# A change to a kernel

A Trainium2 kernel in Tile. Each change is traced through the code before it is run; then its result is given, and at the end why.

## The inputs

From the reference program:

~~~python
D_MODEL = 1024
BATCH = 1
SEQ = 256
DEPTH = 1
D_A = D_MODEL // 2
GMLP_GROUPS = 4
GMLP_CHUNK = 128
D_B = D_MODEL // 2
CONV_WIDTH = 31
HEAD_DIM = 64
N_HEADS = D_MODEL // 128
D_C = N_HEADS * HEAD_DIM
MOBA_BLOCK = 256
MOBA_TOPK = 3
Q_CHUNK = 128
N_BRANCH = 3
D_BRANCH = 512
W_IN_COLS = 3 * D_A + 3 * D_B + 4 * D_C + N_BRANCH * D_MODEL
ALPHA = (2 * DEPTH) ** 0.25
BETA = (8 * DEPTH) ** -0.25
LN_EPS = 1e-5
kernel_name = "hybrid_gmlp_conformer_moba_deepnorm"
_first_inputs = setup_inputs
_narrow_inputs = setup_inputs
_drawn_inputs = setup_inputs
def setup_inputs(seed: int = 0) -> dict:
    key = jax.random.key(seed)
    ks = jax.random.split(key, 16)
    f32 = jnp.float32
    cg_t = GMLP_CHUNK
    return {
        "x": jax.random.normal(ks[0], (BATCH, SEQ, D_MODEL), f32),
        "w_in": jax.random.normal(ks[1], (DEPTH, D_MODEL, W_IN_COLS), f32) * D_MODEL ** -0.5,
        "sg_w": jax.random.normal(ks[2], (DEPTH, GMLP_GROUPS, cg_t, cg_t), f32) * cg_t ** -0.5,
        "sg_b": 1.0 + 0.01 * jax.random.normal(ks[3], (DEPTH, GMLP_GROUPS, cg_t), f32),
        "v_ln_g": 1.0 + 0.02 * jax.random.normal(ks[4], (DEPTH, D_A), f32),
        "v_ln_b": 0.02 * jax.random.normal(ks[5], (DEPTH, D_A), f32),
        "conv_w": jax.random.normal(ks[6], (DEPTH, CONV_WIDTH, D_B), f32) * CONV_WIDTH ** -0.5,
        "conv_b": 0.02 * jax.random.normal(ks[7], (DEPTH, D_B), f32),
        "cv_ln_g": 1.0 + 0.02 * jax.random.normal(ks[8], (DEPTH, D_B), f32),
        "cv_ln_b": 0.02 * jax.random.normal(ks[9], (DEPTH, D_B), f32),
        "w_branch": jax.random.normal(ks[10], (DEPTH, N_BRANCH, D_BRANCH, D_MODEL), f32) * (D_BRANCH ** -0.5) * BETA,
        "w_out": jax.random.normal(ks[11], (DEPTH, D_MODEL, D_MODEL), f32) * (D_MODEL ** -0.5) * BETA,
        "ln_g": 1.0 + 0.02 * jax.random.normal(ks[12], (DEPTH, D_MODEL), f32),
        "ln_b": 0.02 * jax.random.normal(ks[13], (DEPTH, D_MODEL), f32),
    }
def setup_inputs(seed=0):
    import zlib
    import numpy as np
    out = dict(_first_inputs(seed))
    spreads = {}
    factors = {'sg_b': 8.0,
     'v_ln_g': 8.0,
     'v_ln_b': 8.0,
     'conv_b': 8.0,
     'cv_ln_g': 8.0,
     'cv_ln_b': 8.0,
     'ln_g': 2.886,
     'ln_b': 2.747}
    for name, (base, spread) in spreads.items():
        noise = np.random.default_rng([zlib.crc32(name.encode()), seed]).standard_normal(out[name].shape)
        drawn = base * np.exp(spread * noise) if base else spread * noise
        out[name] = jnp.asarray(drawn.astype(out[name].dtype))
    for name, factor in factors.items():
        out[name] = (out[name] * factor).astype(out[name].dtype)
    return out
def setup_inputs(seed=0):
    out = dict(_narrow_inputs(seed))
    wider = {'sg_b': 12.0,
     'v_ln_g': 9.47,
     'v_ln_b': 8.46,
     'cv_ln_g': 8.6,
     'cv_ln_b': 8.63,
     'ln_g': 3.24,
     'ln_b': 3.25}
    for name, times in wider.items():
        mean = out[name].mean()
        out[name] = (mean + times * (out[name] - mean)).astype(out[name].dtype)
    return out
def setup_inputs(seed=0):
    import zlib
    import numpy as np
    out = dict(_drawn_inputs(seed))
    spreads = {}
    factors = {}
    for name, (base, spread) in spreads.items():
        noise = np.random.default_rng([zlib.crc32(name.encode()), seed]).standard_normal(out[name].shape)
        drawn = base * np.exp(spread * noise) if base else spread * noise
        out[name] = jnp.asarray(drawn.astype(out[name].dtype))
    for name, factor in factors.items():
        out[name] = (out[name] * factor).astype(out[name].dtype)
    return out
~~~

## The kernel

This version passes the check below.

~~~python
from contextlib import ExitStack
import concourse.bass as bass
import concourse.tile as tile
from concourse import mybir
from concourse.masks import make_identity
from concourse._compat import with_exitstack
F32 = mybir.dt.float32
F32R = mybir.dt.float32r
BF16 = mybir.dt.bfloat16
AF = mybir.ActivationFunctionType
ALU = mybir.AluOpType
AX = mybir.AxisListType
P = 128
S = 256
D = 1024
KD = D // P
DA = 512
G = 4
H = 8
HD = 64
TAPS = 31
NCH = 4
EPS = 1e-5
ALPHA = 2.0 ** 0.25
BIG = 3.0e38
DIST = 384
WARM = 14
MIDDLE, LATE = slice(512, 704), slice(704, 1024)
CONV = 2
SPLITS = {2: 4, 3: 4, 38: 2, 39: 2, 40: 4, 41: 4}
A_U, A_V, A_G, B_VAL, B_GLU, B_G, C_Q, C_K, C_V, C_G, MERGE = [DA * i for i in range(11)]
PLAN = [
    ("tok", "a_v", A_V), ("ch", "b_glu", B_GLU), ("ch", "b_val", B_VAL), ("ch", "c_q", C_Q),
    ("ch", "c_k", C_K), ("tok", "c_v", C_V), ("tok", "a_u", A_U), ("tok", "a_g", A_G),
    ("ch", "c_g", C_G), ("ch", "b_g", B_G),
    ("tok", "m0a", MERGE), ("tok", "m0b", MERGE + 512), ("br", "br0", 0),
    ("tok", "m2a", MERGE + 2 * D), ("tok", "m2b", MERGE + 2 * D + 512), ("br", "br2", 2),
    ("tok", "m1a", MERGE + D), ("tok", "m1b", MERGE + D + 512), ("br", "br1", 1),
    ("out", "out", 0), ("out", "out", 512),
]
NW = 2 * len(PLAN)
def lay_out_weights(np, w_in, w_branch, w_out):
    parts = []
    for kind, _, c in PLAN:
        for half in range(2):
            if kind == "tok":
                a = w_in[512 * half:512 * (half + 1), c:c + 512].reshape(4, P, 1, 512)
            elif kind == "ch":
                a = w_in[:, c + 256 * half:c + 256 * (half + 1)].reshape(8, P, 2, P)
            elif kind == "br":
                a = w_branch[c][:, 512 * half:512 * (half + 1)].reshape(4, P, 1, 512)
            else:
                a = w_out[512 * half:512 * (half + 1), c:c + 512].reshape(4, P, 1, 512)
            parts.append(a.transpose(1, 2, 0, 3).reshape(P, 2048))
    return np.stack(parts)
@with_exitstack
def hybrid_kernel(ctx: ExitStack, tc: tile.TileContext, xt, x, wts, sgw, chan, rows, out):
    nc = tc.nc
    const = ctx.enter_context(tc.tile_pool(name="const", bufs=1))
    wp = ctx.enter_context(tc.tile_pool(name="wp", bufs=4))
    big = ctx.enter_context(tc.tile_pool(name="big", bufs=19))
    work = ctx.enter_context(tc.tile_pool(name="work", bufs=2))
    mm_ps = ctx.enter_context(tc.tile_pool(name="mm_ps", bufs=4, space=bass.MemoryType.PSUM))
    aux_ps = ctx.enter_context(tc.tile_pool(name="aux_ps", bufs=4, space=bass.MemoryType.PSUM))
    def one(shape, name, dt=F32):
        return const.tile(shape, dt, name=name)
    def four(shape, name, dt=F32):
        return big.tile([P, *shape], dt, name=name, tag="four")
    def steps(n, pieces):
        return [slice(n // pieces * i, n // pieces * (i + 1)) for i in range(pieces)]
    def split(hi, lo, src):
        nc.scalar.copy(hi, src)
        nc.vector.tensor_tensor(lo, src, hi.bitcast(F32), op=ALU.subtract)
    def mm3(o, s, m, start, stop):
        nc.tensor.matmul(o, s[0], m[0], start=start, stop=False)
        nc.tensor.matmul(o, s[0], m[1], start=False, stop=False)
        nc.tensor.matmul(o, s[1], m[0], start=False, stop=stop)
    xh = [four([4, S], f"xh{n}", F32R) for n in range(2)]
    xl = [four([4, S], f"xl{n}", F32R) for n in range(2)]
    raws, his, los = {}, {}, {}
    def load(i, pieces=1):
        raws[i] = wp.tile([P, 2048], F32, name="raw", bufs=3)
        for w in steps(2048, pieces):
            nc.sync.dma_start(raws[i][:, w], wts[i][:, w])
    def split_w(i, pieces=1):
        his[i] = wp.tile([P, 2048], F32R, name="hi")
        los[i] = wp.tile([P, 2048], F32R, name="lo")
        for w in steps(2048, pieces):
            split(his[i][:, w], los[i][:, w], raws[i][:, w])
    idle = one([P, S], "idle", BF16)
    nc.vector.memset(idle, 0.0)
    spare = aux_ps.tile([P, 512], F32, name="aux")
    for _ in range(WARM):
        nc.tensor.matmul(spare[:, 0:S], idle[:, 0:P], idle, start=True, stop=True)
    xr = [four([4, S], f"xr{n}") for n in range(2)]
    for i in range(2):
        raws[i] = wp.tile([P, 2048], F32, name="raw", bufs=3)
        his[i] = wp.tile([P, 2048], F32R, name="hi")
        los[i] = wp.tile([P, 2048], F32R, name="lo")
    for k in range(KD):
        q, kk = divmod(k, 4)
        w = slice(512 * kk, 512 * (kk + 1))
        nc.sync.dma_start(xr[q][:, kk], xt[:, k])
        for n in steps(512, 2 if k == 0 else 1):
            w = slice(512 * kk + n.start, 512 * kk + n.stop)
            nc.sync.dma_start(raws[q][:, w], wts[q][:, w])
    load(2, 2)
    for k in range(KD):
        q, kk = divmod(k, 4)
        w = slice(512 * kk, 512 * (kk + 1))
        with tc.manual_schedule(engines={mybir.EngineType.Activation, mybir.EngineType.DVE}):
            split(xh[q][:, kk], xl[q][:, kk], xr[q][:, kk])
            for n in steps(512, 2 if k == 0 else 1):
                w = slice(512 * kk + n.start, 512 * kk + n.stop)
                split(his[q][:, w], los[q][:, w], raws[q][:, w])
    load(3, 2)
    ident = one([P, P], "ident")
    make_identity(nc, ident)
    ch = one([P, NCH, TAPS + 4], "ch")
    sg_raw = one([P, G, P], "sg_raw")
    vec = four([2, DA], "vec")
    nc.sync.dma_start(vec.rearrange("p a d -> p (a d)"), rows[0:1024].partition_broadcast(P))
    vg, vb = vec[:, 0], vec[:, 1]
    nhalf = one([P, 2], "nhalf")
    nc.gpsimd.memset(nhalf, -0.5)
    ones = one([P, P], "ones")
    nc.gpsimd.memset(ones, 1.0 / DA)
    dist = one([P, DIST], "dist")
    nc.gpsimd.iota(dist[:, 0:P], pattern=[[-1, P]], base=0, channel_multiplier=1,
                   allow_small_or_imprecise_dtypes=True)
    nc.gpsimd.iota(dist[:, P:], pattern=[[-1, S]], base=P, channel_multiplier=1,
                   allow_small_or_imprecise_dtypes=True)
    nc.gpsimd.affine_select(out=dist[:, 0:P], in_=dist[:, 0:P], compare_op=ALU.is_ge, fill=BIG,
                            base=0, pattern=[[-1, P]], channel_multiplier=1)
    nc.gpsimd.affine_select(out=dist[:, P:], in_=dist[:, P:], compare_op=ALU.is_ge, fill=BIG,
                            base=P, pattern=[[-1, S]], channel_multiplier=1)
    glu = one([P, NCH, TAPS - 1 + S], "glu")
    nc.gpsimd.memset(glu[:, :, 0:TAPS - 1], 0.0)
    def more_loads():
        nc.sync.dma_start(ch, chan)
        nc.sync.dma_start(sg_raw, sgw)
        nc.gpsimd.affine_select(out=sg_raw, in_=sg_raw, compare_op=ALU.is_ge, fill=0.0, base=0,
                                pattern=[[0, G], [1, P]], channel_multiplier=-1)
    def rstd_of(var, name):
        n = var.shape[1]
        ve = work.tile([P, n], F32, name=name + "e")
        nc.vector.tensor_scalar(ve, var, EPS, None, op0=ALU.add)
        r = work.tile([P, n], F32, name=name)
        nc.gpsimd.tensor_tensor(r, ve, nhalf[:, 0:n], op=ALU.pow)
        return r
    def layer_norm_rows(dst, src, mean, rstd, g, b):
        nc.vector.scalar_tensor_tensor(dst, src, mean, g, op0=ALU.subtract, op1=ALU.mult)
        nc.vector.scalar_tensor_tensor(dst, dst, rstd, b, op0=ALU.mult, op1=ALU.add)
    def gemm_tok(i, cons, mid):
        pts = [mm_ps.tile([P, 512], F32, name="mm") for _ in range(2)]
        for k in range(KD):
            q, kk = divmod(k, 4)
            for n in steps(512, 2 if (i, k) == (0, 0) else 1):
                cols = slice(512 * kk + n.start, 512 * kk + n.stop)
                w = (his[i + q][:, cols], los[i + q][:, cols])
                for t in range(2):
                    mm3(pts[t][:, n], tuple(z[q][:, kk, P * t:P * (t + 1)] for z in (xh, xl)), w,
                        k == 0 and n.start == 0, k == KD - 1)
            if k == 3:
                mid()
        for t in range(2):
            cons(t, pts[t])
    def gemm_ch(i):
        pt = mm_ps.tile([P, 2, S], F32, name="mm")
        for c in range(2):
            for k in range(KD):
                cols = slice(P * (KD * c + k), P * (KD * c + k + 1))
                mm3(pt[:, c], (his[i][:, cols], los[i][:, cols]),
                    (xh[k // 4][:, k % 4], xl[k // 4][:, k % 4]), k == 0, k == KD - 1)
        return pt
    vn = four([2, DA], "vn")
    ya = four([2, DA], "ya")
    def use_a_v(t, pt):
        st = work.tile([P, 6], F32, name="st")
        nc.vector.bn_stats(st, pt)
        mv = work.tile([P, 2], F32, name="mv")
        nc.vector.bn_aggr(mv, st)
        r = rstd_of(mv[:, 1:2], "vr")
        layer_norm_rows(vn[:, t], pt, mv[:, 0:1], r, vg, vb)
    def spatial(t):
        pz = aux_ps.tile([P, G, P], F32, name="aux")
        for g in range(G):
            nc.tensor.matmul(pz[:, g], sg_raw[:, g], vn[:, t, P * g:P * (g + 1)], start=True, stop=True)
        nc.vector.tensor_tensor(ya[:, t].rearrange("p (g c) -> p g c", g=G), pz,
                                ch[:, :, TAPS + 3, None].to_broadcast([P, G, P]), op=ALU.add)
    sig = four([NCH, S], "sig")
    cv = four([NCH, S], "cv")
    def use_b_glu(h):
        def cons(pt):
            nc.scalar.activation(sig[:, 2 * h:2 * h + 2], pt, AF.Sigmoid)
        return cons
    def use_b_val(h):
        def cons(pt):
            nc.vector.tensor_tensor(glu[:, 2 * h:2 * h + 2, TAPS - 1:], pt, sig[:, 2 * h:2 * h + 2],
                                    op=ALU.mult)
        return cons
    def conv(j):
        for c in range(NCH):
            src = glu[:, c, j:j + S]
            w = ch[:, c, j:j + 1]
            if j == 0:
                nc.vector.tensor_scalar(cv[:, c], src, w, ch[:, c, TAPS:TAPS + 1], op0=ALU.mult,
                                        op1=ALU.add)
            else:
                nc.vector.scalar_tensor_tensor(cv[:, c], src, w, cv[:, c], op0=ALU.mult, op1=ALU.add)
    yh, yl = {}, {}
    gate_b, gate_c = four([NCH, S], "gate_b"), four([NCH, S], "gate_c")
    def new_y(n):
        yh[n], yl[n] = four([NCH, S], f"yh{n}", F32R), four([NCH, S], f"yl{n}", F32R)
    def over_channels(src, name):
        a = work.tile([P, 2, S], F32, name=name + "a", bufs=1)
        nc.gpsimd.tensor_tensor(a, src[:, 0:2], src[:, 2:4], op=ALU.add)
        b = work.tile([P, S], F32, name=name + "b", bufs=1)
        nc.gpsimd.tensor_tensor(b, a[:, 0], a[:, 1], op=ALU.add)
        return b
    sums = {}
    def conv_mean():
        sums[0] = over_channels(cv, "cs")
    def conv_centre():
        pm = aux_ps.tile([P, 512], F32, name="aux")
        nc.tensor.matmul(pm[:, 0:S], ones, sums[0], start=True, stop=True)
        nc.vector.tensor_tensor(cv, cv, pm[:, None, 0:S].to_broadcast([P, NCH, S]), op=ALU.subtract)
        sq = four([NCH, S], "sq")
        nc.scalar.activation(sq, cv, AF.Square)
        sums[1] = over_channels(sq, "cs")
    def conv_var():
        pv = aux_ps.tile([P, 512], F32, name="aux")
        for t in range(2):
            nc.tensor.matmul(pv[:, 2 * t:2 * t + 2], sums[1][:, P * t:P * (t + 1)], ones[:, 0:2],
                             start=True, stop=True)
        sums[2] = rstd_of(pv[:, 0:4:2], "br")
    def conv_scale():
        pr = aux_ps.tile([P, 512], F32, name="aux")
        for t in range(2):
            nc.tensor.transpose(pr[:, P * t:P * (t + 1)], sums[2][:, t:t + 1].to_broadcast([P, P]),
                                ident)
        nc.vector.tensor_tensor(cv, cv, pr[:, None, 0:S].to_broadcast([P, NCH, S]), op=ALU.mult)
    def conv_gate():
        for c in range(NCH):
            nc.scalar.activation(cv[:, c], cv[:, c], AF.Silu, bias=ch[:, c, TAPS + 2:TAPS + 3],
                                 scale=ch[:, c, TAPS + 1:TAPS + 2])
        y = four([NCH, S], "y1")
        nc.vector.tensor_tensor(y, cv, gate_b, op=ALU.mult)
        new_y(1)
        split(yh[1], yl[1], y)
    qs, kd = ([four([NCH, S], f"{n}{r}", F32R) for r in range(2)] for n in ("qs", "kd"))
    kl = four([NCH, S], "kl", F32R)
    own = (slice(0, HD), slice(HD, P))
    v = four([2, DA], "v")
    def use_q(h):
        def cons(pt):
            c = slice(2 * h, 2 * h + 2)
            for r in range(2):
                d, e = own[r], own[1 - r]
                nc.scalar.mul(qs[r][d, c], pt[d], HD ** -0.5)
                nc.vector.scalar_tensor_tensor(qs[r][e, c], pt[d], HD ** -0.5,
                                               qs[r][d, c].bitcast(F32), op0=ALU.mult,
                                               op1=ALU.subtract)
        return cons
    def use_k(h):
        def cons(pt):
            c = slice(2 * h, 2 * h + 2)
            for r in range(2):
                d, e = own[r], own[1 - r]
                split(kd[r][d, c], kl[d, c], pt[d])
                nc.scalar.copy(kd[r][e, c], pt[d])
        return cons
    def use_v(t, pt):
        nc.scalar.copy(v[:, t], pt)
    lg = [four([2, DIST], f"lg{j}") for j in range(H // 2)]
    nmax, tot, inv = (one([P, 2, H], n) for n in ("nmax", "tot", "inv"))
    parts = (slice(0, P), slice(P, DIST))
    def scores(j):
        pq = [aux_ps.tile([P, 512], F32, name="aux") for _ in range(2)]
        for r in range(2):
            d = own[r]
            for t in range(2):
                keys, ts = slice(0, P * (t + 1)), slice(P * t, P * (t + 1))
                nc.tensor.matmul(pq[r][:, parts[t]], qs[r][:, j, ts], kd[r][:, j, keys], start=True,
                                 stop=False)
                nc.tensor.matmul(pq[r][:, parts[t]], qs[r][d, j, ts], kl[d, j, keys], start=False,
                                 stop=True)
        for r in range(2):
            nc.vector.scalar_tensor_tensor(lg[j][:, r], dist, -(2.0 ** -(2 * j + r + 1.0)),
                                           pq[r][:, 0:DIST], op0=ALU.mult, op1=ALU.add)
    def softmax(j):
        hs = slice(2 * j, 2 * j + 2)
        for t in range(2):
            nc.vector.tensor_reduce(nmax[:, t, hs], lg[j][:, :, parts[t]], axis=AX.X, op=ALU.max,
                                    negate=True)
        for r in range(2):
            h = 2 * j + r
            for t in range(2):
                e = lg[j][:, r, parts[t]]
                nc.scalar.activation(e, e, AF.Exp, bias=nmax[:, t, h:h + 1],
                                     accum_out=tot[:, t, h:h + 1])
        nc.vector.reciprocal(inv[:, :, hs], tot[:, :, hs])
        for r in range(2):
            for t in range(2):
                e = lg[j][:, r, parts[t]]
                nc.scalar.mul(e, e, inv[:, t, 2 * j + r:2 * j + r + 1])
    att, turned = {}, {}
    def turn(j):
        for r in range(2):
            pt = aux_ps.tile([P, 512], F32, name="aux")
            for b in range(3):
                nc.tensor.transpose(pt[:, P * b:P * (b + 1)], lg[j][:, r, P * b:P * (b + 1)], ident)
            turned[r] = work.tile([P, DIST], F32, name="turned")
            nc.scalar.copy(turned[r], pt[:, 0:DIST])
    def values(j):
        if j % 2 == 0:
            att[j // 2] = aux_ps.tile([P, 2, S], F32, name="aux")
        for b, (keys, q) in enumerate(((0, slice(0, S)), (1, slice(P, S)))):
            for r in range(2):
                d = HD * (2 * j + r)
                w = turned[r][:, 0:S] if b == 0 else turned[r][:, S:]
                nc.tensor.matmul(att[j // 2][HD * r:HD * (r + 1), j % 2, q], v[:, keys, d:d + HD], w,
                                 start=b == 0, stop=b == 1)
        if j % 2 == 1:
            h = j // 2
            if h == 0:
                new_y(2)
            c = slice(2 * h, 2 * h + 2)
            y = work.tile([P, 2, S], F32, name="y")
            nc.vector.tensor_tensor(y, gate_c[:, c], att[h], op=ALU.mult)
            split(yh[2][:, c], yl[2][:, c], y)
    def use_a_u(t, pt):
        nc.vector.tensor_tensor(ya[:, t], ya[:, t], pt, op=ALU.mult)
    def use_a_g(t, pt):
        gate = work.tile([P, DA], F32, name="ga")
        nc.scalar.activation(gate, pt, AF.Silu)
        nc.vector.tensor_tensor(ya[:, t], ya[:, t], gate, op=ALU.mult)
    def turn_split(dst, t, src):
        pt = aux_ps.tile([P, NCH, P], F32, name="aux")
        for c in range(NCH):
            nc.tensor.transpose(pt[:, c], src[:, P * c:P * (c + 1)], ident)
        split(*(z[:, :, P * t:P * (t + 1)] for z in dst), pt)
    def turn_a(t):
        if t == 0:
            new_y(0)
        turn_split((yh[0], yl[0]), t, ya[:, t])
    def use_gate(gate):
        def for_half(h):
            return lambda pt: nc.scalar.activation(gate[:, 2 * h:2 * h + 2], pt, AF.Silu)
        return for_half
    gates, mixed, mth, mtl, xres, res = {}, {}, {}, {}, {}, {}
    def use_merge(n):
        def cons(t, pt):
            if t == 0:
                gates[n] = four([2, 512], "gate")
            nc.scalar.activation(gates[n][:, t], pt, AF.Sigmoid)
        return cons
    def branch(i, n):
        first, last = n == 0, n == 1
        for t in range(2):
            for half in range(2):
                pt = mm_ps.tile([P, 512], F32, name="mm")
                for c in range(NCH):
                    a = tuple(z[n][:, c, P * t:P * (t + 1)] for z in (yh, yl))
                    cols = slice(512 * c, 512 * (c + 1))
                    mm3(pt, a, (his[i + half][:, cols], los[i + half][:, cols]), c == 0, c == NCH - 1)
                if first and half == 0:
                    mixed[t] = four([D], f"mixed{t}")
                m, g = mixed[t][:, 512 * half:512 * (half + 1)], gates[half][:, t]
                if first:
                    nc.vector.tensor_tensor(m, g, pt, op=ALU.mult)
                else:
                    nc.vector.tensor_tensor(g, g, pt, op=ALU.mult)
                    nc.vector.tensor_tensor(m, m, g, op=ALU.add)
                if last and (t, half) != (0, 0):
                    turn_mixed(*((0, 0) if t == 0 else (half, 1 - half)))
    def turn_mixed(t, half):
        if t == 0:
            mth[half], mtl[half] = (four([NCH, S], f"mt{w}{half}", F32R) for w in "hl")
        turn_split((mth[half], mtl[half]), t, mixed[t][:, 512 * half:512 * (half + 1)])
    fin = one([P, 2, 4, 6], "fin")
    fvec = {}
    def late_loads():
        for t in range(2):
            xres[t] = four([D], f"xres{t}")
            nc.sync.dma_start(xres[t], x[P * t:P * (t + 1)])
        for n in range(2):
            fvec[n] = four([D], f"fvec{n}")
            r0 = 1024 + D * n
            nc.sync.dma_start(fvec[n], rows[r0:r0 + D].partition_broadcast(P))
    def out_part(i, t, c0, cols, n):
        pt = mm_ps.tile([P, 512], F32, name="mm")
        for k in range(KD):
            q, kk = divmod(k, 4)
            w0 = 512 * kk + c0 % 512
            w = (his[i + q][:, w0:w0 + cols], los[i + q][:, w0:w0 + cols])
            mm3(pt[:, 0:cols], tuple(z[q][:, kk, P * t:P * (t + 1)] for z in (mth, mtl)), w, k == 0,
                k == KD - 1)
        if c0 == 0:
            res[t] = four([D], f"res{t}")
        r = res[t][:, c0:c0 + cols]
        nc.vector.scalar_tensor_tensor(r, xres[t][:, c0:c0 + cols], ALPHA, pt[:, 0:cols],
                                       op0=ALU.mult, op1=ALU.add)
        nc.vector.bn_stats(fin[:, t, n], r)
    def finish(t, n):
        r = res[t]
        mv = work.tile([P, 2], F32, name="mv")
        nc.vector.bn_aggr(mv, fin[:, t, 0:n].rearrange("p a b -> p (a b)"))
        mean, rs = mv[:, 0:1], rstd_of(mv[:, 1:2], "vr")
        minus = work.tile([P, 1], F32, name="minus")
        nc.vector.tensor_scalar(minus, mean, -1.0, None, op0=ALU.mult)
        g, b = fvec[0], fvec[1]
        c = LATE
        nc.scalar.activation(r[:, c], r[:, c], AF.Identity, bias=minus)
        nc.gpsimd.tensor_tensor(r[:, c], r[:, c], g[:, c], op=ALU.mult)
        for c in (slice(0, MIDDLE.start), MIDDLE):
            nc.vector.scalar_tensor_tensor(r[:, c], r[:, c], mean, g[:, c], op0=ALU.subtract,
                                           op1=ALU.mult)
        c = MIDDLE
        nc.scalar.mul(r[:, c], r[:, c], rs)
        nc.gpsimd.tensor_tensor(r[:, c], r[:, c], b[:, c], op=ALU.add)
        for c in (slice(0, MIDDLE.start), LATE):
            nc.vector.scalar_tensor_tensor(r[:, c], r[:, c], rs, b[:, c], op0=ALU.mult, op1=ALU.add)
        nc.sync.dma_start(out[P * t:P * (t + 1), 0:MIDDLE.start], r[:, 0:MIDDLE.start])
        nc.scalar.dma_start(out[P * t:P * (t + 1), MIDDLE.start:], r[:, MIDDLE.start:])
    def output(i):
        out_part(i, 0, 0, 512, 0)
        turn_mixed(1, 1)
        out_part(i + 2, 0, 512, 512, 1)
        finish(0, 2)
        out_part(i, 1, 0, 512, 0)
        out_part(i + 2, 1, 512, 256, 1)
        out_part(i + 2, 1, 768, 256, 2)
        finish(1, 3)
    taps = iter(range(TAPS))
    def convs(n):
        for _, j in zip(range(n), taps):
            conv(j)
    def at(f, *args):
        return lambda: f(*args)
    AFTER = {
        "b_glu": ([more_loads], []),
        "b_val": ([at(spatial, 0)], [at(spatial, 1)]),
        "c_v": ([at(scores, 0), at(scores, 1), at(softmax, 0), at(softmax, 1)],
                [at(scores, 2), at(scores, 3), at(softmax, 2), at(softmax, 3)]),
        "a_g": ([], []),
        "c_g": ([at(turn, 0)], [at(turn_a, 0), at(values, 0), at(turn, 1)]),
        "b_g": ([at(turn_a, 1), at(values, 1), at(turn, 2)], [at(values, 2), at(turn, 3)]),
        "m0a": ([at(values, 3)], []),
        "m2a": ([conv_mean], []), "m2b": ([conv_centre], [conv_var]),
        "br2": ([], [conv_scale, conv_gate]),
        "m1b": ([], [late_loads]),
    }
    USE = {"a_v": use_a_v, "b_glu": use_b_glu, "b_val": use_b_val, "c_q": use_q, "c_k": use_k,
           "c_v": use_v, "a_u": use_a_u, "a_g": use_a_g, "c_g": use_gate(gate_c),
           "b_g": use_gate(gate_b)}
    def prefetch(i):
        if 3 < i + 3 < NW:
            load(i + 3)
        if i + 2 < NW:
            split_w(i + 2, SPLITS.get(i + 2, 1))
    for b, (kind, name, c) in enumerate(PLAN):
        i = 2 * b
        def after(half):
            for f in AFTER.get(name, ((), ()))[half]:
                f()
            if b >= 3:
                convs(CONV)
        if kind == "ch":
            for h in range(2):
                prefetch(i + h)
                USE[name](h)(gemm_ch(i + h))
                after(h)
        else:
            prefetch(i)
            prefetch(i + 1)
            if kind == "tok":
                gemm_tok(i, USE[name] if name in USE else use_merge("ab".index(name[2])), at(after, 0))
            elif kind == "br":
                branch(i, c)
            elif c:
                output(i - 2)
            after(1)
def kernel(**inputs):
    import numpy as _np
    import concourse.bacc as _bacc
    import concourse.tile as _tile
    from concourse import mybir as _mybir
    from concourse.bass_utils import run_bass_kernel_spmd as _run
    a = {k: _np.asarray(v) for k, v in inputs.items()}
    x = a["x"].reshape(S, D)
    chan = _np.concatenate([a["conv_w"][0], a["conv_b"], a["cv_ln_g"], a["cv_ln_b"],
                            a["sg_b"].reshape(1, DA)], axis=0)
    arrays = {
        "xt": x.T.reshape(KD, P, S).transpose(1, 0, 2),
        "x": x,
        "wts": lay_out_weights(_np, a["w_in"][0], a["w_branch"][0], a["w_out"][0]),
        "sgw": a["sg_w"][0].transpose(2, 0, 1),
        "chan": chan.reshape(TAPS + 4, NCH, P).transpose(2, 1, 0),
        "rows": _np.concatenate([a["v_ln_g"][0], a["v_ln_b"][0], a["ln_g"][0], a["ln_b"][0]]),
    }
    arrays = {f"in_{k}_dram": _np.ascontiguousarray(v) for k, v in arrays.items()}
    nc = _bacc.Bacc("TRN2", target_bir_lowering=False, num_devices=1)
    args = [nc.dram_tensor(k, v.shape, _mybir.dt.from_np(v.dtype), kind="ExternalInput").ap()
            for k, v in arrays.items()]
    out = nc.dram_tensor("out_0_dram", (S, D), F32, kind="ExternalOutput").ap()
    with _tile.TileContext(nc, schedule_with_timeline_sim=True) as tc:
        hybrid_kernel(tc, *args, out)
    r = _run(nc, [arrays], core_ids=[0])
    return r.results[0]["out_0_dram"].reshape(1, S, D)
~~~

## The check

Each version is built for the chip and then run in the instruction-level simulator with its race detector on. The run must end, and the outputs must be finite and agree with the reference within bounds. A version can fail by a data race, a semaphore race, a deadlock, NaN or inf, wrong values, a read of memory that it has not written, or a refusal by the build. The simulator fills memory that was never written with NaN and refuses most reads of bytes that still belong to an earlier tile. Tile gives a tile its slot at its first write; tiles of one tag take their slots in the order in which the code first writes them, while other ready work may be reordered; a deadlock over slots is found when the kernel is built. The race detector takes semaphore waits and drains, with what follows from them, as order. Queue order serves between TensorE's matmuls and transposes, except in the row-tile case below; on another engine it does not order a compute instruction's write after an earlier compute instruction's read, whatever the distance. It also counts as data races, when nothing orders them, two engines on one PSUM bank and 32-partition quadrant, reads included; two matmuls from different row tiles of one tiling mode into one bank and quadrant; and two Pool instructions in which different Q7 cores both read or both write the same 16 partitions, the cores being counted from each operand's start partition. A wait on an engine's compute instruction covers its earlier compute instructions. Most reads of SBUF or PSUM bytes last written under another tensor's name are refused, padding included.

## Change 1, to the kernel above

~~~diff
--- before.py
+++ after.py
@@ -26,12 +26,12 @@
 DIST = 384
 WARM = 14
 MIDDLE, LATE = slice(512, 704), slice(704, 1024)
-CONV = 2
+CONV = 4
 SPLITS = {2: 4, 3: 4, 38: 2, 39: 2, 40: 4, 41: 4}
 A_U, A_V, A_G, B_VAL, B_GLU, B_G, C_Q, C_K, C_V, C_G, MERGE = [DA * i for i in range(11)]
 PLAN = [
-    ("tok", "a_v", A_V), ("ch", "b_glu", B_GLU), ("ch", "b_val", B_VAL), ("ch", "c_q", C_Q),
-    ("ch", "c_k", C_K), ("tok", "c_v", C_V), ("tok", "a_u", A_U), ("tok", "a_g", A_G),
+    ("tok", "a_v", A_V), ("ch", "c_q", C_Q), ("ch", "c_k", C_K), ("ch", "b_glu", B_GLU),
+    ("ch", "b_val", B_VAL), ("tok", "c_v", C_V), ("tok", "a_u", A_U), ("tok", "a_g", A_G),
     ("ch", "c_g", C_G), ("ch", "b_g", B_G),
     ("tok", "m0a", MERGE), ("tok", "m0b", MERGE + 512), ("br", "br0", 0),
     ("tok", "m2a", MERGE + 2 * D), ("tok", "m2b", MERGE + 2 * D + 512), ("br", "br2", 2),
@@ -439,10 +439,10 @@
     def at(f, *args):
         return lambda: f(*args)
     AFTER = {
-        "b_glu": ([more_loads], []),
-        "b_val": ([at(spatial, 0)], [at(spatial, 1)]),
-        "c_v": ([at(scores, 0), at(scores, 1), at(softmax, 0), at(softmax, 1)],
-                [at(scores, 2), at(scores, 3), at(softmax, 2), at(softmax, 3)]),
+        "c_q": ([more_loads], []),
+        "b_glu": ([], [at(scores, 0), at(scores, 1), at(softmax, 0), at(softmax, 1)]),
+        "b_val": ([at(scores, 2), at(scores, 3), at(softmax, 2), at(softmax, 3)], []),
+        "c_v": ([at(spatial, 0)], [at(spatial, 1)]),
         "a_g": ([], []),
         "c_g": ([at(turn, 0)], [at(turn_a, 0), at(values, 0), at(turn, 1)]),
         "b_g": ([at(turn_a, 1), at(values, 1), at(turn, 2)], [at(values, 2), at(turn, 3)]),
@@ -464,7 +464,7 @@
         def after(half):
             for f in AFTER.get(name, ((), ()))[half]:
                 f()
-            if b >= 3:
+            if b >= 4:
                 convs(CONV)
         if kind == "ch":
             for h in range(2):
~~~

### Trace

**1. The diff, hunk by hunk.**
- `CONV` goes from 2 to 4, so `convs(CONV)` consumes four taps per call. It touches `glu`, `cv` and `ch`.
- `PLAN` is reordered. Indices are now 0 a_v, 1 c_q, 2 c_k, 3 b_glu, 4 b_val, 5 c_v, 6 a_u, 7 a_g, 8 c_g, 9 b_g. It touches the order of weight blocks and the first writes of tag "four".
- `AFTER`: `more_loads` moves to c_q half 0. Scores and softmax 0, 1 move to b_glu half 1, and 2, 3 move to b_val half 0. The two `spatial` calls move to c_v.
- `after`: the guard changes from `b >= 3` to `b >= 4`.

**2. Weight blocks.** Do the reordered blocks still meet their data? `lay_out_weights` walks the same `PLAN`, so block i on the host matches block i in the loop. The entry at b=0 is still "tok". Those at b=1 to 4 are all "ch", each calling `prefetch(i + h)` for both halves. At i=2, `load(5)` and `split_w(4)` run as before, and blocks 2 and 3 keep the layout that their `SPLITS` entries cut. The rotation of `raw` (3), `hi` (4) and `lo` (4) is therefore the same. This closes.

**3. Tap count.** Do four taps per call finish in time? The calls are b=4, 5, 6, 7 with two halves each, eight calls. Seven of them take 28 taps, and the eighth takes taps 28, 29 and 30 before `zip` ends. In its last trip `zip(range(n), taps)` draws from `range` first, so a full call discards no tap: when `range` is exhausted, `taps` is not advanced. All 31 taps are done at b=7, ahead of `conv_mean` at m2a, b=13. The count closes.

**4. Small loads.** Who writes `ch` and `sg_raw` before use? `more_loads` runs in c_q half 0, b=1. The first reader of `ch` is `conv(0)` at b=4, and the first reader of `sg_raw` is `spatial(0)` at b=5. Both come later, and Tile supplies the waits. `vn` is written by `use_a_v` at b=0.

**5. Attention moved earlier.** `scores(0)` and `scores(1)` use head pairs j=0 and j=1. `scores(2)` and `scores(3)` read channels 2 and 3 of `qs`, `kd` and `kl`. `use_q(1)` and `use_k(1)` write those at b=1 and b=2, before b=3. Each `scores` first writes two `aux` tiles, read by the two `scalar_tensor_tensor` calls into `lg[j]`. Nothing holds the four slots afterwards. `values` and `use_v` keep their order: `v` is written at b=5, and `values(0)` runs at b=8.

**6. Slots of tag "four", 19 of them.** Could the new order deadlock? First writes are now:
- 1 to 7: xr0, xr1, the four x splits and vec
- 8: vn
- 9, 10: qs0, qs1
- 11 to 13: kd0, kl, kd1
- 14: sig
- 15, 16: lg0, lg1
- 17, 18: lg2, lg3
- 19: cv, in `conv(0)`
- 20, 21: ya, v
- 22: gate_c
- 23, 24: yh0, yl0
- 25: gate_b
- 26, 27: yh2, yl2

Nineteen tiles fit without any release. For the next ones, xr0, xr1 and vec are already finished. So are qs0, qs1, kd0, kd1 and kl after `scores(3)`, and sig after `use_b_val(1)`. vn follows after `spatial(1)`. That gives ten releases by the end of b=5, enough up to tile 29. By the gates and `mixed`, tiles 28 to 31, the `turn` calls have also freed lg0 and more of its group, and `turn_a(1)` has freed ya. Every release depends only on earlier code, so no cycle forms.

**7. The guard against b_val.** When does the first `conv` run relative to the full `glu`? In the earlier plan b_val stood at b=2 and the guard was `b >= 3`, so both halves of `glu` were complete. Now b_val is b=4 and the guard is `b >= 4`. For a "ch" block the loop does `USE[name](h)(gemm_ch(i + h))` and then `after(h)`.

At h=0, `use_b_val(0)` writes `glu[:, 0:2, 30:286]`. Then `after(0)` issues scores and softmax 2 and 3, and since 4 >= 4 it calls `convs(4)`.

**8. Following conv(0).** It loops `for c in range(NCH)`, c = 0 to 3, with `src = glu[:, c, j:j + S]`. For c=2, j=0 it reads `glu[:, 2, 0:256]`. The only prior write there is `nc.gpsimd.memset(glu[:, :, 0:TAPS - 1], 0.0)`, columns 0 to 29. Columns 30 to 255 of channels 2 and 3 are written by `use_b_val(1)`, which is traced at h=1, after this call.

Could Tile defer the convolution past that write? Its dependencies follow trace order. The read comes first, so the later write becomes a write after read and must wait for the convolution. No legal schedule places the data first. `glu` comes from the `const` pool with its own slot, and no earlier tile supplied those bytes.

**9. Consequence.** Taps 0 to 3 all read the unwritten part, columns 30 to j+255 of channels 2 and 3. Were that read let through, `conv(0)` would put the simulator's NaN fill into `cv[:, 2:4]`. Every later tap adds onto `cv`, so such a NaN would stay in it. The h=1 call, taps 4 to 7, reads complete data and cannot remove it.

**10. Other legality.** No instruction has new operand kinds. The conv remains VectorE reading SBUF with `[P,1]` scalars, and the PSUM tiles and their banks are used as before. The guarded write after read on `glu` carries Tile's ordering, so it adds no race.

**11. Weighing.** The slot order, the tap count and the early loads close. The certain fault on every schedule is the first convolution in b_val half 0, which reads half of `glu` before anything writes it. Its first symptom is a read of never-written memory; NaN in `cv` would be the same fault seen one step later. The forecast is failure by that read, with a NaN report as the nearest alternative.

Verdict before the run: it reads memory that it has not written, or goes out of bounds (chance of passing: 2 in 100).

### Result

The version read memory that it had not written, or went out of bounds.

~~~text
RuntimeError: Attempt to read data for sbuf tensor glu_205 (id: 28) accessed memory that's partially uninitialized
~~~

## Trying a fix

Step 8 found this fault: `glu_205` (id 28) is the `glu` tile, and "partially uninitialized" fits the unwritten columns of channels 2 and 3 under `b >= 4`. The first `convs` call must follow `use_b_val(1)`; a guard on block and half supplies that and keeps the early start.

~~~diff
--- before.py
+++ after.py
@@ -465,5 +465,5 @@
             for f in AFTER.get(name, ((), ()))[half]:
                 f()
-            if b >= 4:
+            if (b, half) >= (4, 1):
                 convs(CONV)
         if kind == "ch":
~~~

The first `conv` now follows both `glu` writes. Half 1 of b=4 and six calls in b=5 to 7 take 28 taps; b=8 half 0 takes the last three, before `conv_mean` at b=13. `cv` stays the 19th tile of tag "four", ahead of `ya` and `v`, so slot order is unchanged. The remaining risk is a second fault in the moved attention or `spatial` calls, which the first one hid; their producers all come earlier. Chance of passing: 91 in 100.

The patched version passed the check.

The run confirms that the moved first call and the rest of the change pass together; the patched version was not run on a chip. The guard cures the fault; it also holds back channels 0 and 1, whose data is complete after half 0. It gives up the convolution call in b_val half 0, and the last three taps move to c_g half 0. Limiting that early call to channels 0 and 1, with channels 2 and 3 caught up later, would be another place to mend.

## Why change 1 failed

Tile keeps the order in which the code makes conflicting accesses: a read written before its producer becomes the earlier side of a write after read, so the producer waits for it. Before the change, `if b >= 3:` with b_val at b = 2 put both halves ahead of the first convolution.

A chip would be harmed too (not run). By the code, taps 0 to 3 of channels 2 and 3 would use whatever bytes SBUF held, and later taps add onto that `cv`.

The trace in hindsight. Steps 7 and 8 decided it: they set the b_val position against the guard, and compared the columns that `conv(0)` reads with those written by then. Step 11 is false in "reads half of `glu` before anything writes it": the memset had written columns 0 to 29 of every channel, as step 8 says. Step 4 is false in "the first reader of `sg_raw` is `spatial(0)` at b=5": the `affine_select` in `more_loads` already reads it at b=1, after the DMA that writes it, so nothing changes in the outcome. The recounts of the eight convolution calls and of the first writes of tag "four" hold; the patched version still makes eight calls that take taps, each one half later. The first result settles the choice between an unwritten read and a later NaN report: the read was stopped first.

To carry over. When a block list is reordered while a numeric guard starts a consumer, check that the guard's first trip comes after every half of the producing block that writes what the trip reads, not merely in the same block; compare the consumer's full channel range with what one half writes.
